# A change to a kernel

A Trainium2 kernel in raw Bass. Each change is traced through the code before it is run; then its result is given, and at the end why.

## The inputs

From the reference program:

~~~python
D_MODEL = 1024
BATCH = 1
SEQ = 1024
DEPTH = 1
CHUNK = 64
NORM_EPS = 1e-6
HG_HEADS = 4
HG_DK = 128
HG_DV = 128
HG_KEY = HG_HEADS * HG_DK
HG_VAL = HG_HEADS * HG_DV
GLA_HEADS = 4
GLA_DK = 64
GLA_DV = 128
GLA_KEY = GLA_HEADS * GLA_DK
GLA_VAL = GLA_HEADS * GLA_DV
GLA_RANK = 16
GLA_TAU = 16.0
ML_HEADS = 4
ML_DK = 64
ML_DV = 128
ML_KEY = ML_HEADS * ML_DK
ML_VAL = ML_HEADS * ML_DV
CONV_K = 4
D_MIX = HG_VAL + GLA_VAL + ML_VAL
SEGMENTS = (
    ("hg_q", HG_KEY), ("hg_f", HG_KEY), ("hg_i", HG_VAL), ("hg_z", HG_VAL),
    ("gla_q", GLA_KEY), ("gla_k", GLA_KEY), ("gla_v", GLA_VAL), ("gla_a", GLA_RANK), ("gla_z", GLA_VAL),
    ("ml_q", ML_KEY), ("ml_k", ML_KEY), ("ml_v", ML_VAL), ("ml_i", ML_HEADS), ("ml_f", ML_HEADS),
    ("ml_o", ML_VAL), ("ml_z", ML_VAL),
)
N_IN = (3 * HG_KEY + HG_VAL) - HG_KEY + HG_VAL + (2 * GLA_KEY + 2 * GLA_VAL + GLA_RANK) + (2 * ML_KEY + 3 * ML_VAL + 2 * ML_HEADS)
_first_inputs = first_inputs
RET_HEADS = 4
def setup_inputs(seed=0):
    out = dict(first_inputs(seed))
    for name, value in second_inputs(seed + 1).items():
        if name != "x":
            out[name + "_2"] = value
    for name, value in third_inputs(seed + 2).items():
        if name != "x":
            out[name + "_3"] = value
    return out
def setup_inputs(seed=0):
    import zlib
    import numpy as np
    out = dict(_drawn_inputs(seed))
    spreads = {}
    factors = {}
    for name, (base, spread) in spreads.items():
        noise = np.random.default_rng([zlib.crc32(name.encode()), seed]).standard_normal(out[name].shape)
        drawn = base * np.exp(spread * noise) if base else spread * noise
        out[name] = jnp.asarray(drawn.astype(out[name].dtype))
    for name, factor in factors.items():
        out[name] = (out[name] * factor).astype(out[name].dtype)
    return out
~~~

## The kernel

This version passes the check below. Parts that the changes do not touch are left out, as marked.

~~~python
from contextlib import ExitStack
import numpy as np
import concourse.bass as bass
from concourse import mybir
from concourse.alu_op_type import AluOpType as ALU
ACT = mybir.ActivationFunctionType
F32 = mybir.dt.float32
U32 = mybir.dt.uint32
P = 128
T = 1024
D = 1024
KD = D // P
C = 128
NCH = T // C
NORM_EPS = 1e-6
LN_EPS = 1e-5
# ... lines 17 to 23 left out
class Chain:
    def __init__(self, eng, sem, base=0):
        self.eng, self.sem, self.base, self.k = eng, sem, base, 0
    def __call__(self, ins):
        self.k += 1
        ins.then_inc(self.sem, 1)
        self.eng.wait_ge(self.sem, self.base + self.k)
    def ends(self, per):
        assert self.k == per, (self.k, per)
# ... lines 33 to 39 left out
def chunks(ap, n=NCH):
    return ap.rearrange("p (c t) -> p c t", c=n)
class Stage:
# ... lines 43 to 54 left out
    def sb(self, name, shape, dt=F32):
        return self.ctx.enter_context(self.nc.sbuf_tensor(f"{self.name}_{name}", shape, dt))
    def sem(self, name):
        self.sems.append(self.nc.alloc_semaphore(f"{self.name}_{name}"))
        return self.sems[-1]
    def block(self):
        block = self.ctx.enter_context(self.nc.Block())
        @block.gpsimd
        def _(pool):
            for s in Stage.ended:
                pool.sem_clear(s)
        return block
class Core:
    pass
def pair(core, n):
    return core.ps[:, n * T:(n + 1) * T]
def project_half(pe, out, w, h, half, m=P, c0=0, nk=KD):
    t = slice(half * 512, half * 512 + 512)
    for k in range(nk):
        ins = pe.matmul(out[0:m, t], w[:, k * P + c0:k * P + c0 + m], h[:, k, t], start=(k == 0), stop=(k == nk - 1))
    return ins
def project_features(pe, out, w, h, m=P, c0=0, nk=KD):
    for half in range(2):
        ins = project_half(pe, out, w, h, half, m, c0, nk)
    return ins
# ... lines 80 to 82 left out
        ins = pe.matmul(o, h[:, k, c * C:c * C + C], w[:, k * P:k * P + P],
                        start=(k == 0), stop=(k == nk - 1 and bias is None))
    if bias is not None:
        ins = pe.matmul(o, ones[0:1, :], bias, start=False, stop=True)
# ... lines 87 to 89 left out
        ins = project_chunk(pe, out, w, h, c, ones, bias, nk)
# ... lines 91 to 100 left out
class Filler:
    def __init__(self, core, st, name, pair_n, wt, first, park, park_first, kinds, ring=2):
        self.core, self.wt, self.first, self.park, self.park_first = core, wt, first, park, park_first
# ... lines 104 to 108 left out
        self.done, self.kept = st.sem(name + "_done"), st.sem(name + "_kept")
    def load(self, sp, u, head=False):
        for i in range(self.n):
            at = (self.first + i) * P if head else sp.snap(u * (self.n * P) + (self.first + i) * P)
            if not head or i >= self.ring:
                sp.wait_ge(self.done, u * self.n + (i + 1 - self.ring))
            src = self.wt[at:at + P, :] if head else self.wt[bass.ds(at, P), :]
            sp.dma_start(self.w[:, i % self.ring, :], src).then_inc(self.loaded[i % self.ring], 16)
    def multiply(self, pe, u, i, part=0, parts=1):
        s, (layout, _, bias) = i % self.ring, self.kinds[i]
# ... lines 119 to 127 left out
        else:
            row = self.core.brow[0:1, bass.ds(u * P + bias, P)]
            for c in range(part * NCH // parts, (part + 1) * NCH // parts):
# ... lines 131 to 136 stand in the diff
        if i >= self.ring:
            act.wait_ge(self.stored[s], u * (16 * self.n // self.ring) + 16 * (i // self.ring))
        kw = {"bias": self.core.col_at(bias, u)} if layout == "features" and bias else {}
# ... lines 140 to 142 left out
        act.dma_start(self.park[bass.ds(at, P), :], self.kept_sb[:, s, :]).then_inc(self.stored[s], 16)
    def begin(self, act):
        act.sem_inc(self.kept, 1)
    def end(self, act, u):
        for s in range(self.ring):
            act.wait_ge(self.stored[s], u * (16 * self.n // self.ring) + 16 * (self.n // self.ring))
def load_input(core, x_dram):
    nc = core.nc
    with Stage(nc, "ldx") as st:
# ... lines 152 to 154 left out
        block = st.block()
        @block.sync
        def _(sp):
            for c in range(NCH):
                if c >= 2:
                    sp.wait_ge(turned, c - 1)
                sp.dma_start(xin[:, c % 2, :], x_dram[c * P:(c + 1) * P, :]).then_inc(loaded[c % 2], 16)
# ... lines 162 to 172 left out
        def _(dve):
# ... lines 174 to 185 stand in the diff
                if k >= 2:
                    act.wait_ge(summed, k - 1)
                act.activation(sq[:, k % 2, :], src[:, k, :], ACT.Square).then_inc(squared, 1)
            act.wait_ge(summed, KD)
            act.activation(rstd[:, :], pair(core, 0), ACT.Sqrt, bias=core.const(eps)).then_inc(rooted, 1)
        @block.tensor
        def _(pe):
            for k in range(KD):
                pe.wait_ge(squared, k + 1)
                for half in range(2):
                    ins = pe.matmul(pair(core, 0)[:, half * 512:half * 512 + 512], core.mean_d[:, :],
                                    sq[:, k % 2, half * 512:half * 512 + 512],
                                    start=(k == 0), stop=(k == KD - 1))
                ins.then_inc(summed, 1)
        @block.vector
        def _(dve):
            dve.wait_ge(rooted, 1)
            step = Chain(dve, normed)
            step(dve.reciprocal(rstd[:, :], rstd[:, :]))
            for k in range(KD):
                dve.scalar_tensor_tensor(dst[:, k, :], src[:, k, :], core.col(gain, k), rstd[:, :],
                                         ALU.mult, ALU.mult)
def out_projection(core, name, y, nk, wt, dst, gate=None):
    with Stage(core.nc, name) as st:
        w = st.sb("w", [P, 2, nk * P])
        loaded = [st.sem("w_loaded0"), st.sem("w_loaded1")]
        done, added = st.sem("projected"), st.sem("added")
        block = st.block()
        @block.sync
        def _(sp):
            for s in range(2):
                sp.dma_start(w[:, s, :], wt[s * P:(s + 1) * P, :]).then_inc(loaded[s], 16)
            with sp.Fori(1, KD // 2) as i:
                for s in range(2):
                    sp.wait_ge(done, 2 * i + (s - 1))
                    sp.dma_start(w[:, s, :], wt[bass.ds(i * (2 * P) + s * P, P), :]).then_inc(loaded[s], 16)
        @block.tensor
        def _(pe):
            with pe.Fori(0, KD // 2) as i:
                for s in range(2):
                    pe.wait_ge(loaded[s], 16 * i + 16)
                    pe.wait_ge(added, 2 * i + (s + 1))
                    project_features(pe, pair(core, s), w[:, s, :], y, nk=nk).then_inc(done, 1)
        @block.vector
        def _(dve):
            dve.sem_inc(added, 2)
            with dve.Fori(0, KD // 2) as i:
                for s in range(2):
                    dve.wait_ge(done, 2 * i + (s + 1))
                    o = dst[:, bass.ds(2 * i + s, 1), :].rearrange("p a t -> p (a t)")
                    dve.tensor_tensor(o, pair(core, s), o, ALU.add).then_inc(added, 1)
# ... lines 237 to 241 left out
        block = st.block()
        @block.tensor
        def _(pe):
            for c in range(NCH):
                if c >= 2:
                    pe.wait_ge(copied, c - 1)
                for k in range(KD):
                    ins = pe.transpose(pair(core, c % 2)[:, k * P:(k + 1) * P],
                                       src[:, k, c * C:(c + 1) * C], core.ident[:, :])
                ins.then_inc(turned, 1)
        @block.vector
        def _(dve):
            for c in range(NCH):
                dve.wait_ge(turned, c + 1)
                if c >= 2:
                    dve.wait_ge(stored[c % 2], 16 * (c // 2))
                dve.tensor_copy(rows[:, c % 2, :], pair(core, c % 2)).then_inc(copied, 1)
        @block.sync
        def _(sp):
            for c in range(NCH):
                sp.wait_ge(copied, c + 1)
                sp.dma_start(out_dram[c * P:(c + 1) * P, :], rows[:, c % 2, :]).then_inc(stored[c % 2], 16)
            for s in range(2):
                sp.wait_ge(stored[s], 16 * (NCH // 2))
# ... lines 266 to 269 left out
def flat(ap):
    return ap.rearrange("p a t -> p (a t)")
def gla_gates(core, wt, tile, w_a2, gl):
    with Stage(core.nc, "glagate") as st:
# ... lines 274 to 277 left out
        w_loaded, a2_loaded, a_done, a_kept, logit_done, mag_ready, softened, dve_step, act_step = (
            st.sem(n) for n in ("w_loaded", "a2_loaded", "a_done", "a_kept", "logit_done", "mag_ready",
                                "softened", "dve_step", "act_step"))
        block = st.block()
        @block.sync
        def _(sp):
            sp.dma_start(w[:, :], wt[tile * P:(tile + 1) * P, :]).then_inc(w_loaded, 16)
            sp.dma_start(wa2[:, :], w_a2).then_inc(a2_loaded, 16)
# ... lines 286 to 323 left out
        dve_step, exped, shifted = st.sem("dve_step"), st.sem("exped"), st.sem("shifted")
        block = st.block()
# ... lines 326 to 338 left out
        def _(act):
            act.wait_ge(shifted, 1)
            act.activation(e[:, :], e[:, :], ACT.Exp).then_inc(exped, 1)
def vector_decay_branch(core, name, nsub, units, wt, first, col_q, col_k, col_z, brow, wcol, y, gl=None):
# ... lines 343 to 353 left out
        att = st.sb("att", [P, nsub, T])
        state = st.sb("state", [P, NCH, nsub * P])
        ktok, sq = qs[:, 0, :], qs[:, 1, :]
        S = {n: st.sem(n) for n in (
            "proj_done", "evacuated", "unit_free", "qk_ready", "gate_ready", "log_ready", "expo_ready", "expd",
            "factors", "level_done", "att_kept", "keys_turned", "keys_kept", "update_done", "state_ready",
            "out_done", "squared", "mean_done", "rooted", "dve_step", "passed")}
        A, B = [pair(core, 0), pair(core, 1)], [pair(core, 2), pair(core, 3)]
# ... lines 362 to 364 left out
        block = st.block()
        @block.sync
        def _(sp):
            load_tiles(sp, core, st, wt, w, loaded, S["proj_done"], first, nt, units)
# ... lines 369 to 490 left out
                    dve.tensor_scalar(k[:, :], b[:, :], -1.0, 1.0, ALU.mult, ALU.add).then_inc(S["gate_ready"], 1)
# ... lines 492 to 540 left out
def ml_gates(core, wt, tile, rows_dram, cols):
    H = 4
# ... lines 543 to 546 left out
        w_loaded, proj_done, mag_ready, softened, b_ready, exped, turned, dve_step, act_step, stored, copied = (
            st.sem(n) for n in ("w_loaded", "proj_done", "mag_ready", "softened", "b_ready", "exped", "turned",
                                "dve_step", "act_step", "stored", "copied"))
        block = st.block()
        @block.sync
        def _(sp):
            sp.dma_start(w[:, :], wt[tile * P:(tile + 1) * P, :]).then_inc(w_loaded, 16)
            sp.wait_ge(exped, 1)
            for n, r in enumerate((b, eb, em)):
                sp.dma_start(rows_dram[n * H:(n + 1) * H, :], r[:, :]).then_inc(stored, 16)
            sp.wait_ge(stored, 48)
# ... lines 558 to 602 left out
def mlstm_branch(core, wt, first, rows_dram, cols, y):
    order = ["q", "k", "v0", "v1", "o0", "o1", "z0", "z1"]
    nt, ring, units, nsub, H = len(order), 4, 2, 2, 4
    colv = cols[:, :].rearrange("p (n c h) -> p n c h", n=3, c=NCH)
    with Stage(core.nc, "ml") as st:
# ... lines 608 to 616 left out
        att = st.sb("att", [P, nsub, T])
# ... lines 618 to 620 left out
        S = {n: st.sem(n) for n in (
            "proj_done", "evacuated", "unit_free", "conv_done", "silu_done", "qk_ready", "expo_ready", "expd",
            "prod_done", "att_ready", "keys_turned", "keys_kept", "update_done", "state_ready", "out_done",
            "h_ready", "squared", "mean_done", "rooted", "dve_step")}
        A, B = [pair(core, 0), pair(core, 1)], [pair(core, 2), pair(core, 3)]
# ... lines 626 to 629 left out
        block = st.block()
# ... lines 631 to 701 left out
        def _(act):
            with act.Fori(0, units) as u:
                for t, what in enumerate(order):
# ... lines 705 to 711 left out
                    else:
                        n = int(what[1])
                        dst = og[:, n, :] if what[0] == "o" else flat(y[:, bass.ds(u * nsub + n, 1), :])
                        ins = act.activation(dst, src, ACT.Sigmoid if what[0] == "o" else ACT.Silu,
                                             bias=core.col_at("ml_" + what[0], u * nsub + n))
# ... lines 717 to 801 left out
def block_1(core, d):
    with Stage(core.nc, "b1") as st:
        core.hT = st.sb("hT", [P, KD, T])
        core.brow = st.sb("brow", [1, 3 * 512])
        y = st.sb("y", [P, 4, T])
        with Stage(core.nc, "b1row") as s2:
            got = s2.sem("brow_loaded")
            block = s2.block()
            @block.sync
            def _(sp):
                sp.dma_start(core.brow[:, :], d["b1_vrow"]).then_inc(got, 16)
                sp.wait_ge(got, 16)
# ... lines 814 to 827 left out
    rms_norm(core, "fin1", core.xT, "final_norm_w", core.xT)
RH, RDK, RDV = 4, 256, 512
CW = 31
# ... lines 831 to 837 stand in the diff
        return s, s + P
    out = []
# ... lines 840 to 849 stand in the diff
    idx = np.arange(C, dtype=f)
    zeta = np.exp(lg[:, None] * (f(C - 1.0) - idx)).astype(f) * f(RDK ** -0.5)
    out = [("norm_gain_2", i["norm_gain_2"][0]), ("conv_b_2", i["conv_dw_b_2"][0]),
# ... lines 853 to 856 left out
def lay_out_2(i, d):
    f = np.float32
    d["w2"] = in_tiles(i["w_in_2"][0], tile_order_2())
    d["wret"] = out_tiles(i["w_ret_proj_2"][0])
    d["wconv"] = out_tiles(i["w_conv_proj_2"][0])
    d["wo2"] = out_tiles(i["w_out_2"][0])
# ... lines 863 to 869 left out
    dec = np.where(diff >= 0, np.exp(lg[:, None, None] * np.maximum(diff, 0)), 0).astype(f) * f(RDK ** -0.5)
# ... lines 871 to 930 stand in the diff
                sp.dma_start(w[:, s, :], wt[s * P:(s + 1) * P, :]).then_inc(w_loaded[s], 16)
                sp.dma_start(sg[:, s, :], gates[(first + s) * P:(first + s + 1) * P, :]).then_inc(g_loaded[s], 16)
            with sp.Fori(1, KD // 2) as i:
                for s in range(2):
                    sp.wait_ge(done, 2 * i + (s - 1))
                    sp.dma_start(w[:, s, :], wt[bass.ds(i * (2 * P) + s * P, P), :]).then_inc(w_loaded[s], 16)
                    sp.wait_ge(added, 2 * i + (s + 1))
# ... lines 938 to 943 stand in the diff
                    pe.wait_ge(added, 2 * i + (s + 1))
                    project_features(pe, pair(core, s), w[:, s, :], y, nk=nk).then_inc(done, 1)
        @block.vector
        def _(dve):
            dve.sem_inc(added, 2)
            with dve.Fori(0, KD // 2) as i:
                step = Chain(dve, dve_step, i * 2)
                for s in range(2):
                    dve.wait_ge(g_loaded[s], 16 * i + 16)
                    dve.wait_ge(done, 2 * i + (s + 1))
                    o = flat(dst[:, bass.ds(2 * i + s, 1), :])
                    if accumulate:
                        step(dve.tensor_tensor(sg[:, s, :], pair(core, s), sg[:, s, :], ALU.mult))
                        dve.tensor_tensor(o, o, sg[:, s, :], ALU.add).then_inc(added, 1)
                    else:
                        dve.tensor_tensor(o, pair(core, s), sg[:, s, :], ALU.mult).then_inc(added, 1)
                step.ends(2 if accumulate else 0)
def retention_branch(core, wt, d):
    order = ["q0", "q1", "k0", "k1", "v0", "v1", "v2", "v3", "g0", "g1", "g2", "g3"]
    nt, ring, units, NV = len(order), 4, RH, RDV // P
    with Stage(core.nc, "ret") as st:
        w = st.sb("w", [P, ring, D])
# ... lines 966 to 973 stand in the diff
        R = st.sb("R", [P, 2, 2 * RDV])
        turn = ktok[:, :, :].rearrange("p c d -> p (c d)").rearrange("p (a t) -> p a t", a=2)
        sq = v[:, :, :, :].rearrange("p c n d -> p (c n d)").rearrange("p (n t) -> p n t", n=NV)
        S = {n: st.sem(n) for n in (
# ... lines 978 to 984 stand in the diff
            sp.dma_start(rope[:, :, :].rearrange("p a t -> p (a t)"), d["c_rope"]).then_inc(S["tables"], 16)
            sp.dma_start(tab[:, :, :, :].rearrange("p a h t -> p (a h t)"), d["c_ret"]).then_inc(S["tables"], 16)
            sp.sem_inc(S["o_free"], 1)
            for t in range(nt):
# ... lines 989 to 994 stand in the diff
            with sp.Fori(1, units) as u:
                for t in range(nt):
                    sp.wait_ge(S["proj_done"], u * nt + (t + 1 - ring))
                    if t == ring:
                        sp.wait_ge(S["o_ready"], u)
                        store(u - 1)
                    sp.dma_start(w[:, t % ring, :], wt[bass.ds(u * (nt * P) + t * P, P), :]).then_inc(loaded[t % ring], 16)
# ... lines 1002 to 1007 stand in the diff
                sp.dma_start(d["o_park"][at:at + P, :], o[:, j, :]).then_inc(S["stored"], 16)
            sp.wait_ge(S["stored"], 16 * NV * units)
        @block.tensor
        def _(pe):
            with pe.Fori(0, units) as u:
                pe.wait_ge(S["unit_free"], u + 1)
                for t, what in enumerate(order):
# ... lines 1015 to 1017 left out
                    project = project_tokens if what[0] == "v" else project_features
                    project(pe, B[t % 2], w[:, t % ring, :], core.hT).then_inc(S["proj_done"], 1)
                pe.wait_ge(S["roped"], u * 2 + 2)
# ... lines 1021 to 1027 stand in the diff
                    for c in range(NCH):
# ... lines 1029 to 1034 stand in the diff
                for c in range(NCH):
                    cs = slice(c * C, c * C + C)
                    if c < NCH - 1:
                        if c >= 2:
                            pe.wait_ge(S["r_ready"], u * (NCH - 1) + (c - 1))
                        for i in range(2):
# ... lines 1041 to 1068 stand in the diff
                    src, n = B[t % 2], int(what[1])
                    if what[0] == "v":
# ... lines 1071 to 1076 left out
                for i in range(2):
                    wait_alone(act, S["keys_turned"], u * 2 + (i + 1), S["passed"])
                    act.activation(ktok[:, :, i * P:(i + 1) * P], chunks(B[i]), ACT.Copy,
# ... lines 1080 to 1092 stand in the diff
            dve.sem_inc(S["unit_free"], 1)
            dve.wait_ge(S["tables"], 32)
            with dve.Fori(0, units) as u:
                step = Chain(dve, S["dve_step"], u * per)
                for n, x in enumerate((q, k)):
# ... lines 1098 to 1101 left out
                    step(dve.tensor_tensor(x[:, 1, :], x[:, 1, :], rope[:, 0, :], ALU.mult))
                    dve.tensor_tensor(x[:, 0, :], x[:, 0, :], turn[:, 0, :], ALU.subtract)
# ... lines 1104 to 1110 stand in the diff
                dve.tensor_tensor(qc, qc, tab[:, 1, bass.ds(u, 1), :].to_broadcast([P, 2 * NCH, C]), ALU.mult) \
                    .then_inc(S["q_decayed"], 1)
                for c in range(NCH - 1):
# ... lines 1114 to 1116 left out
                    else:
                        dve.wait_ge(S["out_done"], u * NCH + c)
                        ins = dve.scalar_tensor_tensor(R[:, (c + 1) % 2, :], R[:, c % 2, :],
                                                       core.col_at("gamma_chunk", u), B[c % 2], ALU.mult, ALU.add)
# ... lines 1121 to 1127 stand in the diff
                for j in range(NV):
                    ins = dve.scalar_tensor_tensor(o[:, j, :], o[:, j, :], core.col_at("ret_gn", u * NV + j),
# ... lines 1130 to 1133 left out
                dve.sem_inc(S["unit_free"], 1)
                step.ends(per)
def conv_branch(core, wt, first, uT, gate):
    nt = 3
    with Stage(core.nc, "conv") as st:
        w = st.sb("w", [P, nt, D])
        loaded = [st.sem(f"w_loaded{t}") for t in range(nt)]
        sg, val = st.sb("sg", [P, T]), st.sb("val", [P, T])
        pad = st.sb("pad", [P, CW - 1 + T])
        proj_done, evacuated, consumed, dve_step = (st.sem(n) for n in ("proj_done", "evacuated", "consumed", "dve_step"))
        block = st.block()
        @block.sync
        def _(sp):
            load_tiles(sp, core, st, wt, w, loaded, proj_done, first, nt, KD)
        @block.tensor
        def _(pe):
            with pe.Fori(0, KD) as u:
                for t in range(nt):
                    pe.wait_ge(loaded[t], 16 * u + 16)
                    pe.wait_ge(evacuated, u * nt + (t + 1))
                    project_features(pe, pair(core, t), w[:, t, :], core.hT).then_inc(proj_done, 1)
# ... lines 1155 to 1178 left out
def conv_norm(core, uT, gate):
    with Stage(core.nc, "cnorm") as st:
        sq, rstd = st.sb("sq", [P, 2, T]), st.sb("rstd", [P, T])
        mean_done, centred, squared, summed, rooted, scaled, activated, dve_step = (
            st.sem(n) for n in ("mean_done", "centred", "squared", "summed", "rooted", "scaled", "activated", "dve_step"))
        block = st.block()
# ... lines 1185 to 1198 left out
        def _(act):
# ... lines 1200 to 1206 left out
            for k in range(KD):
                act.wait_ge(scaled, k + 1)
                act.activation(uT[:, k, :], uT[:, k, :], ACT.Silu, bias=core.col("ln_b_2", k)).then_inc(activated, 1)
        @block.vector
        def _(dve):
            step = Chain(dve, dve_step)
            dve.wait_ge(mean_done, 1)
            for k in range(KD):
                dve.tensor_tensor(uT[:, k, :], uT[:, k, :], pair(core, 0), ALU.subtract).then_inc(centred, 1)
            dve.wait_ge(rooted, 1)
# ... lines 1217 to 1220 left out
            for k in range(KD):
                dve.wait_ge(activated, k + 1)
                dve.tensor_tensor(uT[:, k, :], uT[:, k, :], gate[:, k, :], ALU.mult)
# ... lines 1224 to 1250 stand in the diff
                 ("g_sb", D), ("g_ssd", D), ("g_rw", D)])
SB_TILE, SSD_TILE, SSD_UNIT, RW_LO, RW_TILE, GATE3 = 0, 16, 19, 35, 36, 52
def tile_order_3():
    def tile(name, n):
        s = SEG3[name][0] + n * P
        return s, min(s + P, SEG3[name][1])
# ... lines 1257 to 1278 left out
def lay_out_3(i, d):
# ... lines 1280 to 1285 left out
    same = s // 64 == t // 64
# ... lines 1287 to 1302 stand in the diff
    order = ["q", "k", "v", "g"]
    nt, units = 4, 4
    steps = [(b, sub) for b in reversed(range(NCH)) for sub in range(2)]
    NS = len(steps)
    with Stage(core.nc, "sb") as st:
        w = st.sb("w", [P, nt, D])
        loaded = [st.sem(f"w_loaded{t}") for t in range(nt)]
        q, k = st.sb("q", [P, T]), st.sb("k", [P, T])
        v = st.sb("v", [P, NCH, P])
        neg, soft, keep, later, att = (st.sb(n, [P, 2, T]) for n in ("neg", "soft", "keep", "later", "att"))
        diag = st.sb("diag", [P, 2, C])
        zeros = st.sb("zeros", [P, 512])
        S = {n: st.sem(n) for n in (
            "proj_done", "evacuated", "unit_free", "q_scaled", "z_done", "mag_ready", "softened", "keep_ready",
            "sum_done", "att_expd", "att_ready", "out_done", "dve_step", "act_step")}
        Z, O = [pair(core, 0), pair(core, 1)], pair(core, 2)
        fill = Filler(core, st, "xz", 3, wt, SSD_UNIT, xz_park, 0, [("features", ACT.Copy, None), ("features", ACT.Silu, None)] * 2)
# ... lines 1320 to 1322 left out
        block = st.block()
# ... lines 1324 to 1449 left out
def ssd_gates(core, wt, rows_dram, cols, bt, ct, btok, cb):
    H = SSH
# ... lines 1452 to 1454 left out
        raw, mag, dt, cs, ec, de = (st.sb(n, [H, T]) for n in ("raw", "mag", "dt", "cs", "ec", "de"))
# ... lines 1456 to 1460 left out
        block = st.block()
        @block.sync
        def _(sp):
            for n in range(3):
                sp.dma_start(w[:, n, :], wt[(SSD_TILE + n) * P:(SSD_TILE + n + 1) * P, :]).then_inc(w_loaded, 16)
            sp.wait_ge(exped, 1)
            sp.dma_start(rows_dram[0:H, :], cs[:, :]).then_inc(stored, 16)
            sp.dma_start(rows_dram[H:2 * H, :], ec[:, :]).then_inc(stored, 16)
            sp.wait_ge(stored, 32)
# ... lines 1470 to 1542 left out
def ssd_branch(core, xz_park, rows_dram, cols, ct, btok, cb, y):
    units, per_group, H = 8, 4, SSH
    colv = cols[:, :].rearrange("p (n c h) -> p n c h", n=3, c=NCH)
    with Stage(core.nc, "ssd") as st:
# ... lines 1547 to 1550 left out
        att, cdec = (st.sb(n, [P, 2, T]) for n in ("att", "cdec"))
        state = st.sb("state", [P, NCH, P])
        S = {n: st.sem(n) for n in (
            "unit_done", "out_free", "conv_done", "activated", "expo_ready", "expd", "att_ready",
            "x_turned", "x_ready", "update_done", "state_ready", "out_done", "dve_step")}
        loaded, z_loaded = [st.sem("loaded0"), st.sem("loaded1")], [st.sem("z_loaded0"), st.sem("z_loaded1")]
        A, _, X, U = (pair(core, n) for n in range(4))
        def g_rows(g):
            return slice(g * 64, g * 64 + 64)
        block = st.block()
# ... lines 1561 to 1609 left out
        def _(act):
            with act.Fori(0, units) as u:
                act.wait_ge(S["conv_done"], u + 1)
                act.activation(xs[:, :], xs[:, :], ACT.Silu, bias=core.col_at("ssd_cb", u)).then_inc(S["activated"], 1)
                for sub in range(2):
                    act.wait_ge(S["expo_ready"], u * 2 + (sub + 1))
                    act.activation(att[:, sub, :], att[:, sub, :], ACT.Exp).then_inc(S["expd"], 1)
# ... lines 1617 to 1678 left out
        w_loaded, done, kept, mixed, step_sem, out = (st.sem(n) for n in ("w_loaded", "done", "kept", "mixed", "dve_step", "out"))
        block = st.block()
        @block.sync
        def _(sp):
            sp.dma_start(w[:, :], wt[RW_LO * P:(RW_LO + 1) * P, :]).then_inc(w_loaded, 16)
        @block.tensor
        def _(pe):
            pe.wait_ge(w_loaded, 16)
            project_features(pe, pair(core, 0), w, core.hT).then_inc(done, 1)
        @block.scalar
        def _(act):
            act.wait_ge(done, 1)
            act.activation(raw[:, 1:], pair(core, 0), ACT.Copy).then_inc(kept, 1)
            act.wait_ge(mixed, 1)
            act.activation(lo[0:64, :], lo[0:64, :], ACT.Tanh).then_inc(out, 1)
        @block.vector
        def _(dve):
            step = Chain(dve, step_sem)
            step(dve.memset(raw[:, 0:1], 0.0))
            dve.wait_ge(kept, 1)
            step(dve.tensor_tensor(delta[:, :], raw[:, 0:T], raw[:, 1:], ALU.subtract))
            dve.scalar_tensor_tensor(lo[:, :], delta[:, :], core.col("mu_lo", 0), raw[:, 1:], ALU.mult, ALU.add) \
                .then_inc(mixed, 1)
def rwkv_branch(core, wt, w_up, lo, F, y, gate_park):
    order = ["r", "k", "v", "g"]
    nt, units = 4, 4
# ... lines 1705 to 1722 left out
        S = {n: st.sem(n) for n in (
            "up_loaded", "proj_done", "evacuated", "unit_free", "raw_free", "mixed", "silu_done", "low_done", "low_kept",
            "kk_raw", "squared", "normed", "rooted", "bonus_in", "bonus_done", "cum_ready", "expd", "factors", "turned", "tok_ready",
            "prods", "prods2", "kept", "level_a", "y_done", "y_kept", "xyx", "x_ready", "w_done", "w_kept",
            "u_done", "u_kept", "sa_done", "sa_ready", "m_done", "m_ready", "out_done", "out_kept",
            "mean_done", "centred", "sq2", "var_done", "rooted2", "dve_step", "passed")}
# ... lines 1729 to 2026 left out
def block_3(core, d):
    nc = core.nc
    with Stage(nc, "b3") as st:
# ... lines 2030 to 2033 left out
        with Stage(nc, "consts3") as s2:
            got = s2.sem("consts_loaded")
            block = s2.block()
            @block.sync
            def _(sp):
# ... lines 2039 to 2046 stand in the diff
            rwkv_branch(core, d["w3"], d["w_up"], lo, core.xT, y, d["gate_park"])
            weighted_projection(core, "yrw", y, 4, d["wrw"], d["gate_park"], 2 * KD, core.xT, False)
# ... lines 2049 to 2052 left out
        with Stage(nc, "ssds") as s2:
            y = s2.sb("y", [P, KD, T])
            with Stage(nc, "ssdp") as s3:
                cols = s3.sb("cols", [P, 3 * NCH * SSH])
                bt, ct, btok, cb = (s3.sb("bt", [P, T]), s3.sb("ct", [P, T]), s3.sb("btok", [P, NCH, P]),
                                    s3.sb("cb", [P, 2, T]))
# ... lines 2059 to 2066 stand in the diff
                 ("gla_v", 512), ("gla_a", 16), ("gla_z", 512), ("ml_q", 256), ("ml_k", 256), ("ml_v", 512),
                 ("ml_i", 4), ("ml_f", 4), ("ml_o", 512), ("ml_z", 512)])
def tile_order_1():
    def tile(name, n):
        s = SEG1[name][0] + n * P
        return s, min(s + P, SEG1[name][1])
# ... lines 2073 to 2147 left out
def build(nc, d, out, index, blocks=(1, 2, 3)):
# ... lines 2149 to 2151 left out
    with ExitStack() as ctx:
        core.ps = ctx.enter_context(nc.psum_tensor("ps", [P, 8 * 512], F32))
        core.xT = ctx.enter_context(nc.sbuf_tensor("xT", [P, KD, T], F32))
# ... lines 2155 to 2162 left out
        with Stage(nc, "consts") as st:
            got = st.sem("consts_loaded")
            block = st.block()
            @block.sync
            def _(sp):
                for n in names:
                    sp.dma_start(tiles[n][:, :], d["c_" + n]).then_inc(got, 16)
                sp.dma_start(core.level_mask[:, :, :].rearrange("p l t -> p (l t)"), d["c_level_mask"]).then_inc(got, 16)
                sp.dma_start(core.cols[:, :], d["cols"]).then_inc(got, 16)
                sp.wait_ge(got, 16 * (len(names) + 2))
# ... lines 2173 to 2194 left out
~~~

## The check

Each version is built for the chip and then run in the instruction-level simulator with its race detector on. The run must end, and the outputs must be finite and agree with the reference within bounds. A version can fail by a data race, a semaphore race, a deadlock, NaN or inf, wrong values, a read of memory that it has not written, or a refusal by the build. The simulator fills memory that was never written with NaN and refuses most reads of bytes that still belong to an earlier tile.

## Change 1, to the kernel above

~~~diff
--- before.py
+++ after.py
@@ -131,6 +131,9 @@
                 ins = project_chunk(pe, self.out, w, h, c, self.core.ones, row)
         if part == parts - 1:
             ins.then_inc(self.done, 1)
+    def advance(self, pe, u, begin, end):
+        for n in range(begin, end):
+            self.multiply(pe, u, n // 16, n % 16, 16)
     def keep(self, act, u, i):
         s, (layout, func, bias) = i % self.ring, self.kinds[i]
         act.wait_ge(self.done, u * self.n + (i + 1))
@@ -174,12 +177,18 @@
             for c in range(NCH):
                 dve.wait_ge(turned, c + 1)
                 dve.tensor_copy(core.xT[:, :, c * C:(c + 1) * C], chunks(pair(core, c % 2))).then_inc(kept, 1)
-def rms_norm(core, name, src, gain, dst, eps=NORM_EPS):
+def rms_norm(core, name, src, gain, dst, eps=NORM_EPS, park=None):
     with Stage(core.nc, name) as st:
         sq = st.sb("sq", [P, 2, T])
         rstd = st.sb("rstd", [P, T])
-        squared, summed, rooted, normed = (st.sem(n) for n in ("squared", "summed", "rooted", "normed"))
+        squared, summed, rooted, normed, parked = (st.sem(n) for n in ("squared", "summed", "rooted", "normed", "parked"))
         block = st.block()
+        @block.sync
+        def _(sp):
+            if park is not None:
+                for k in range(KD):
+                    sp.dma_start(park[k * P:(k + 1) * P, :], src[:, k, :]).then_inc(parked, 16)
+                sp.wait_ge(parked, 16 * KD)
         @block.scalar
         def _(act):
             for k in range(KD):
@@ -831,7 +840,7 @@
 SEG2 = segments([("val", D), ("glu", D), ("gate", D), ("q", RH * RDK), ("k", RH * RDK), ("v", RH * RDV),
                  ("rg", RH * RDV), ("ga", D), ("gb", D)])
 RET_TILES = 12
-GB_TILE, CONV_TILE, GA_TILE = RH * RET_TILES, RH * RET_TILES + KD, RH * RET_TILES + KD + 3 * KD
+GATE_TILE, CONV_TILE = RH * RET_TILES, RH * RET_TILES + 2 * KD
 def tile_order_2():
     def tile(name, n):
         s = SEG2[name][0] + n * P
@@ -840,10 +849,10 @@
     for h in range(RH):
         out += [tile("q", 2 * h), tile("q", 2 * h + 1), tile("k", 2 * h), tile("k", 2 * h + 1)]
         out += [tile(n, 4 * h + j) for n in ("v", "rg") for j in range(4)]
-    out += [tile("gb", e) for e in range(KD)]
+    out += [tile(n, e) for n in ("gb", "ga") for e in range(KD)]
     for e in range(KD):
         out += [tile("glu", e), tile("val", e), tile("gate", e)]
-    return out + [tile("ga", e) for e in range(KD)]
+    return out
 def columns_2(i):
     f = np.float32
     lg = np.log1p(-np.exp2(f(-5.0) - np.arange(RH, dtype=f))).astype(f)
@@ -871,60 +880,24 @@
     xi = np.exp(lg[:, None] * (idx + 1)).astype(f)
     d["c_ret"] = np.concatenate([dec.transpose(1, 0, 2).reshape(P, RH * C),
                                  np.broadcast_to(xi.reshape(1, RH * C), (P, RH * C))], 1)
-def gated_projection(core, name, y, nk, wt, wg, first_g, h, dst, accumulate):
-    with Stage(core.nc, name) as st:
-        w, g = st.sb("w", [P, 2, nk * P]), st.sb("g", [P, 2, D])
-        sg = st.sb("sg", [P, 2, T])
-        w_loaded = [st.sem("w_loaded0"), st.sem("w_loaded1")]
-        g_loaded = [st.sem("g_loaded0"), st.sem("g_loaded1")]
-        done, gate_ready, added, dve_step = (st.sem(n) for n in ("projected", "gate_ready", "added", "dve_step"))
-        block = st.block()
-        @block.sync
-        def _(sp):
-            for s in range(2):
-                sp.dma_start(g[:, s, :], wg[(first_g + s) * P:(first_g + s + 1) * P, :]).then_inc(g_loaded[s], 16)
-                sp.dma_start(w[:, s, :], wt[s * P:(s + 1) * P, :]).then_inc(w_loaded[s], 16)
-            with sp.Fori(1, KD // 2) as i:
-                for s in range(2):
-                    sp.wait_ge(done, 2 * i + (s - 1))
-                    sp.dma_start(g[:, s, :], wg[bass.ds(i * (2 * P) + (first_g + s) * P, P), :]).then_inc(g_loaded[s], 16)
-                    sp.dma_start(w[:, s, :], wt[bass.ds(i * (2 * P) + s * P, P), :]).then_inc(w_loaded[s], 16)
-        @block.tensor
-        def _(pe):
-            with pe.Fori(0, KD // 2) as i:
-                for s in range(2):
-                    pe.wait_ge(g_loaded[s], 16 * i + 16)
-                    pe.wait_ge(w_loaded[s], 16 * i + 16)
-                    pe.wait_ge(added, 2 * i + (s + 1))
-                    project_features(pe, pair(core, 2 + s), g[:, s, :], h)
-                    project_features(pe, pair(core, s), w[:, s, :], y, nk=nk).then_inc(done, 1)
-        @block.scalar
-        def _(act):
-            with act.Fori(0, KD // 2) as i:
-                for s in range(2):
-                    act.wait_ge(done, 2 * i + (s + 1))
-                    act.activation(sg[:, s, :], pair(core, 2 + s), ACT.Sigmoid).then_inc(gate_ready, 1)
-        @block.vector
-        def _(dve):
-            dve.sem_inc(added, 2)
-            with dve.Fori(0, KD // 2) as i:
-                step = Chain(dve, dve_step, i * 2)
-                for s in range(2):
-                    dve.wait_ge(gate_ready, 2 * i + (s + 1))
-                    o = flat(dst[:, bass.ds(2 * i + s, 1), :])
-                    if accumulate:
-                        step(dve.tensor_tensor(sg[:, s, :], pair(core, s), sg[:, s, :], ALU.mult))
-                        dve.tensor_tensor(o, o, sg[:, s, :], ALU.add).then_inc(added, 1)
-                    else:
-                        dve.tensor_tensor(o, pair(core, s), sg[:, s, :], ALU.mult).then_inc(added, 1)
-                step.ends(2 if accumulate else 0)
-def weighted_projection(core, name, y, nk, wt, gates, first, dst, accumulate):
+def weighted_projection(core, name, y, nk, wt, gates, first, dst, accumulate, back=None,
+                        y_dram=None):
     with Stage(core.nc, name) as st:
         w, sg = st.sb("w", [P, 2, nk * P]), st.sb("sg", [P, 2, T])
         w_loaded = [st.sem("w_loaded0"), st.sem("w_loaded1")]
         g_loaded = [st.sem("g_loaded0"), st.sem("g_loaded1")]
-        done, added, dve_step = (st.sem(n) for n in ("projected", "added", "dve_step"))
+        done, added, dve_step, back_loaded, y_loaded = (
+            st.sem(n) for n in ("projected", "added", "dve_step", "back_loaded", "y_loaded"))
         block = st.block()
+        @block.scalar
+        def _(act):
+            if y_dram is not None:
+                for n in range(nk):
+                    act.dma_start(y[:, n, :], y_dram[n * P:(n + 1) * P, :]).then_inc(y_loaded, 16)
+            if back is not None:
+                for k in range(KD):
+                    act.dma_start(back[0][:, k, :], back[1][k * P:(k + 1) * P, :]).then_inc(back_loaded, 16)
+                act.wait_ge(back_loaded, 16 * KD)
         @block.sync
         def _(sp):
             for s in range(2):
@@ -938,6 +911,8 @@
                     sp.dma_start(sg[:, s, :], gates[bass.ds(i * (2 * P) + (first + s) * P, P), :]).then_inc(g_loaded[s], 16)
         @block.tensor
         def _(pe):
+            if y_dram is not None:
+                pe.wait_ge(y_loaded, 16 * nk)
             with pe.Fori(0, KD // 2) as i:
                 for s in range(2):
                     pe.wait_ge(w_loaded[s], 16 * i + 16)
@@ -966,8 +941,8 @@
         loaded = [st.sem(f"w_loaded{t}") for t in range(ring)]
         rope = st.sb("rope", [P, 2, T])
         tab = st.sb("tab", [P, 2, RH, C])
-        q, k = st.sb("q", [P, 2, T]), st.sb("k", [P, 2, T])
-        v = st.sb("v", [P, NCH, NV, P])
+        q, k = core.xT[:, 0:2, :], core.xT[:, 2:4, :]
+        v = core.xT[:, 4:8, :].rearrange("p a t -> p (a t)").rearrange("p (c n d) -> p c n d", c=NCH, n=NV)
         g, o = st.sb("g", [P, NV, T]), st.sb("o", [P, NV, T])
         att = st.sb("att", [P, T])
         ktok = st.sb("ktok", [P, NCH, RDK])
@@ -978,7 +953,10 @@
             "tables", "proj_done", "evacuated", "unit_free", "roped", "prod_done", "att_ready", "q_decayed",
             "keys_turned", "keys_kept", "update_done", "r_ready", "out_done", "o_kept", "mean_done", "centred",
             "squared", "var_done", "rooted", "o_ready", "stored", "o_free", "dve_step", "passed")}
-        A, B = [pair(core, 0), pair(core, 1)], [pair(core, 2), pair(core, 3)]
+        A, B = pair(core, 0), [pair(core, 2), pair(core, 3)]
+        fill = Filler(core, st, "gates", 1, wt, GATE_TILE, d["gate_park"], 0, [("features", ACT.Sigmoid, None)] * (2 * KD // units))
+        cut = [8, 24]
+        per_chunk_parts = (cut[1] - cut[0]) // NCH
         block = st.block()
         @block.sync
         def _(sp):
@@ -989,6 +967,7 @@
                 if t >= ring:
                     sp.wait_ge(S["proj_done"], t + 1 - ring)
                 sp.dma_start(w[:, t % ring, :], wt[t * P:(t + 1) * P, :]).then_inc(loaded[t % ring], 16)
+            fill.load(sp, 0, True)
             def store(u):
                 for j in range(NV):
                     sp.dma_start(d["o_park"][bass.ds(u * (NV * P) + j * P, P), :], o[:, j, :]).then_inc(S["stored"], 16)
@@ -1002,6 +981,7 @@
                 stored = sp.snap(u * (16 * NV))
                 sp.wait_ge(S["stored"], stored)
                 sp.sem_inc(S["o_free"], 1)
+                fill.load(sp, u)
             sp.wait_ge(S["o_ready"], units)
             for j in range(NV):
                 at = ((units - 1) * NV + j) * P
@@ -1021,7 +1001,7 @@
                 for c in range(NCH):
                     cs = slice(c * C, c * C + C)
                     for i in range(2):
-                        ins = pe.matmul(A[0][:, cs], k[:, i, cs], q[:, i, cs], start=(i == 0), stop=(i == 1))
+                        ins = pe.matmul(A[:, cs], k[:, i, cs], q[:, i, cs], start=(i == 0), stop=(i == 1))
                 ins.then_inc(S["prod_done"], 1)
                 pe.wait_ge(S["evacuated"], u * nt + nt)
                 for i in range(2):
@@ -1029,6 +1009,7 @@
                         cs = slice(c * C, c * C + C)
                         ins = pe.transpose(B[i][:, cs], k[:, i, cs], core.ident[:, :])
                     ins.then_inc(S["keys_turned"], 1)
+                fill.advance(pe, u, 0, cut[0])
                 pe.wait_ge(S["keys_kept"], u * 2 + 2)
                 pe.wait_ge(S["att_ready"], u + 1)
                 pe.wait_ge(S["q_decayed"], u + 1)
@@ -1041,28 +1022,31 @@
                             ins = pe.matmul(B[c % 2][:, i * RDV:(i + 1) * RDV], ktok[:, c, i * P:(i + 1) * P],
                                             v[:, c, :, :].rearrange("p n d -> p (n d)"), start=True, stop=True)
                         ins.then_inc(S["update_done"], 1)
+                    fill.advance(pe, u, cut[0] + c * per_chunk_parts, cut[0] + (c + 1) * per_chunk_parts)
                     if c >= 2:
                         pe.wait_ge(S["o_kept"], u * NCH + (c - 1))
                     if c >= 1:
                         pe.wait_ge(S["r_ready"], u * (NCH - 1) + c)
                     for j in range(NV):
-                        dst = A[0][:, (c % 2) * 512 + j * P:(c % 2) * 512 + (j + 1) * P]
+                        dst = A[:, (c % 2) * 512 + j * P:(c % 2) * 512 + (j + 1) * P]
                         ins = pe.matmul(dst, v[:, c, j, :], att[:, cs], start=True, stop=(c == 0))
                         if c >= 1:
                             for i in range(2):
                                 ins = pe.matmul(dst, R[:, c % 2, i * RDV + j * P:i * RDV + (j + 1) * P],
                                                 q[:, i, cs], start=False, stop=(i == 1))
                     ins.then_inc(S["out_done"], 1)
-                for src, ready, n, done in ((o, "o_kept", NCH, "mean_done"), (sq, "squared", 1, "var_done")):
+                for src, ready, n, done, end in ((o, "o_kept", NCH, "mean_done", 3 * 16), (sq, "squared", 1, "var_done", 4 * 16)):
                     pe.wait_ge(S[ready], u * n + n)
                     for half in range(2):
                         for j in range(NV):
-                            ins = pe.matmul(A[1][:, half * 512:half * 512 + 512], core.mean_v[:, :],
+                            ins = pe.matmul(A[:, half * 512:half * 512 + 512], core.mean_v[:, :],
                                             src[:, j, half * 512:half * 512 + 512],
                                             start=(j == 0), stop=(j == NV - 1))
                     ins.then_inc(S[done], 1)
+                    fill.advance(pe, u, cut[1] if n > 1 else 3 * 16, end)
         @block.scalar
         def _(act):
+            fill.begin(act)
             with act.Fori(0, units) as u:
                 for t, what in enumerate(order):
                     act.wait_ge(S["proj_done"], u * nt + (t + 1))
@@ -1080,13 +1064,19 @@
                                    scale=core.col_at("zeta", u)).then_inc(S["keys_kept"], 1)
                 act.wait_ge(S["o_free"], u + 1)
                 for c in range(NCH):
+                    if c == (16 - cut[0]) // per_chunk_parts - 1:
+                        fill.keep(act, u, 0)
                     act.wait_ge(S["out_done"], u * NCH + (c + 1))
-                    src = A[0][:, (c % 2) * 512:(c % 2) * 512 + 512].rearrange("p (n t) -> p n t", n=NV)
+                    src = A[:, (c % 2) * 512:(c % 2) * 512 + 512].rearrange("p (n t) -> p n t", n=NV)
                     act.activation(o[:, :, c * C:c * C + C], src, ACT.Copy).then_inc(S["o_kept"], 1)
+                fill.keep(act, u, 1)
                 act.wait_ge(S["centred"], u + 1)
                 act.activation(sq, o[:, :, :], ACT.Square).then_inc(S["squared"], 1)
+                fill.keep(act, u, 2)
                 act.wait_ge(S["var_done"], u + 1)
-                act.activation(att[:, :], A[1], ACT.Sqrt, bias=core.const(LN_EPS)).then_inc(S["rooted"], 1)
+                act.activation(att[:, :], A, ACT.Sqrt, bias=core.const(LN_EPS)).then_inc(S["rooted"], 1)
+                fill.keep(act, u, 3)
+                fill.end(act, u)
         @block.vector
         def _(dve):
             per = 2 * 2 + 2
@@ -1104,7 +1094,7 @@
                     dve.tensor_tensor(x[:, 1, :], x[:, 1, :], turn[:, 1, :], ALU.add).then_inc(S["roped"], 1)
                     dve.wait_ge(S["roped"], u * 2 + (n + 1))
                 dve.wait_ge(S["prod_done"], u + 1)
-                dve.tensor_tensor(chunks(att[:, :]), chunks(A[0]),
+                dve.tensor_tensor(chunks(att[:, :]), chunks(A),
                                   tab[:, 0, bass.ds(u, 1), :].to_broadcast([P, NCH, C]), ALU.mult) \
                     .then_inc(S["att_ready"], 1)
                 qc = q[:, :, :].rearrange("p a (c t) -> p (a c) t", t=C)
@@ -1121,7 +1111,7 @@
                     ins.then_inc(S["r_ready"], 1)
                     dve.wait_ge(S["r_ready"], u * (NCH - 1) + (c + 1))
                 dve.wait_ge(S["mean_done"], u + 1)
-                dve.tensor_tensor(o[:, :, :], o[:, :, :], A[1].unsqueeze(1).to_broadcast([P, NV, T]), ALU.subtract) \
+                dve.tensor_tensor(o[:, :, :], o[:, :, :], A.unsqueeze(1).to_broadcast([P, NV, T]), ALU.subtract) \
                     .then_inc(S["centred"], 1)
                 dve.wait_ge(S["rooted"], u + 1)
                 step(dve.reciprocal(att[:, :], att[:, :]))
@@ -1224,27 +1214,20 @@
 def block_2(core, d):
     with Stage(core.nc, "b2") as st:
         core.hT = st.sb("hT", [P, KD, T])
-        rms_norm(core, "rms2", core.xT, "norm_gain_2", core.hT)
+        rms_norm(core, "rms2", core.xT, "norm_gain_2", core.hT, park=d["x_park"])
+        mixed = core.xT
         retention_branch(core, d["w2"], d)
-        mixed = st.sb("mixed", [P, KD, T])
         with Stage(core.nc, "retout") as s2:
             o = s2.sb("o", [P, RH * RDV // P, T])
-            with Stage(core.nc, "oload") as s3:
-                got = s3.sem("o_loaded")
-                block = s3.block()
-                @block.sync
-                def _(sp):
-                    for n in range(RH * RDV // P):
-                        sp.dma_start(o[:, n, :], d["o_park"][n * P:(n + 1) * P, :]).then_inc(got, 16)
-                    sp.wait_ge(got, 16 * (RH * RDV // P))
-            gated_projection(core, "yb", o, RH * RDV // P, d["wret"], d["w2"], GB_TILE, core.hT, mixed, False)
+            weighted_projection(core, "yb", o, RH * RDV // P, d["wret"], d["gate_park"], 0, mixed, False, y_dram=d["o_park"])
         with Stage(core.nc, "convs") as s2:
             uT, gate = s2.sb("uT", [P, KD, T]), s2.sb("gate", [P, KD, T])
             conv_branch(core, d["w2"], CONV_TILE, uT, gate)
             conv_norm(core, uT, gate)
-            gated_projection(core, "ya", uT, KD, d["wconv"], d["w2"], GA_TILE, core.hT, mixed, True)
-        out_projection(core, "o2", mixed, KD, d["wo2"], core.xT)
-    rms_norm(core, "fin2", core.xT, "final_gain_2", core.xT)
+            weighted_projection(core, "ya", uT, KD, d["wconv"], d["gate_park"], KD, mixed, True,
+                                back=(core.hT, d["x_park"]))
+        out_projection(core, "o2", mixed, KD, d["wo2"], core.hT)
+        rms_norm(core, "fin2", core.hT, "final_gain_2", core.xT)
 SBW, SSH, RWW = 512, 16, 512
 SEG3 = segments([("sb_q", SBW), ("sb_k", SBW), ("sb_v", SBW), ("sb_g", SBW), ("z", D), ("xs", D), ("bm", P), ("cm", P),
                  ("dt", SSH), ("r", RWW), ("k", RWW), ("v", RWW), ("rw_g", RWW), ("lo", P),
@@ -1287,16 +1270,6 @@
     d["c_mat3"] = np.concatenate([same, same / 64.0, s >= t], 1).astype(np.float32)
     level0 = level_masks()[:, 0, :]
     d["c_mask3"] = np.concatenate([s < t, s <= t, level0.T], 1).astype(np.float32)
-def park(core, src, dram, back=False):
-    with Stage(core.nc, "unpark" if back else "park") as st:
-        moved = st.sem("moved")
-        block = st.block()
-        @block.sync
-        def _(sp):
-            for k in range(KD):
-                a, b = dram[k * P:(k + 1) * P, :], src[:, k, :]
-                sp.dma_start(*((b, a) if back else (a, b))).then_inc(moved, 16)
-            sp.wait_ge(moved, 16 * KD)
 def spans(lo):
     return [(max(lo, h * 512), h * 512 + 512) for h in range(2) if lo < h * 512 + 512]
 def stick_breaking_branch(core, wt, y, xz_park):
@@ -2039,8 +2012,7 @@
                 sp.dma_start(mats[:, :, :].rearrange("p a b -> p (a b)"), d["c_mat3"]).then_inc(got, 16)
                 sp.dma_start(masks[:, :, :].rearrange("p a b -> p (a b)"), d["c_mask3"]).then_inc(got, 16)
                 sp.wait_ge(got, 32)
-        rms_norm(core, "rms3", core.xT, "norm_g_3", core.hT)
-        park(core, core.xT, d["x_park"])
+        rms_norm(core, "rms3", core.xT, "norm_g_3", core.hT, park=d["x_park"])
         with Stage(nc, "rws") as s2:
             y, lo = s2.sb("y", [P, 4, T]), s2.sb("lo", [P, T])
             rwkv_low_rank(core, d["w3"], lo)
@@ -2059,8 +2031,8 @@
                 ssd_gates(core, d["w3"], d["ssd_rows"], cols, bt, ct, btok, cb)
                 ssd_branch(core, d["xz_park"], d["ssd_rows"], cols, ct, btok, cb, y)
             rms_norm(core, "rms_ssd", y, "ssd_ng", y)
-            weighted_projection(core, "yssd", y, KD, d["wssd"], d["gate_park"], KD, core.xT, True)
-        park(core, core.hT, d["x_park"], back=True)
+            weighted_projection(core, "yssd", y, KD, d["wssd"], d["gate_park"], KD, core.xT, True,
+                                back=(core.hT, d["x_park"]))
         out_projection(core, "o3", core.xT, KD, d["wo3"], core.hT)
         rms_norm(core, "fin3", core.hT, "final_g_3", core.xT)
 SEG1 = segments([("hg_q", 512), ("hg_f", 512), ("hg_i", 512), ("hg_z", 512), ("gla_q", 256), ("gla_k", 256),
~~~

### Trace

1. Diff, in order.
 - `Filler.advance`: sixteenths of tiles over `multiply`.
 - `rms_norm`: optional sync DMAs of `src` to `park`, semaphore `parked`.
 - Tile order: `GATE_TILE` 48, gb, ga, then `CONV_TILE` 64.
 - `gated_projection` removed; `weighted_projection` gains `back` and `y_dram` DMAs on the scalar queue.
 - Retention: `q`, `k`, `v` move into `core.xT`; `A` becomes pair 0 only; a Filler takes pair 1 (banks 2, 3), with `load`, `advance`, `keep`, `end`.
 - `block_2`: `mixed = core.xT`, x restored into `core.hT`, final norm from `hT` to `xT`.
 - `block_3`: both `park` stages folded into neighbours.

2. `rms_norm` park. Does a write to `src` meet the DMA read? Both parked calls have src `xT` and dst `hT`; the squares go to `sq`. Eight DMAs give 128 and `sp.wait_ge(parked, 16 * KD)` holds the block open. Calls with src equal to dst (`fin1`, `rms_ssd`) pass no park.

3. Tile indices. `out` after retention has 48 tiles; gb sits at 48..55, ga at 56..63, conv from 64. `GATE_TILE` = 48 and `CONV_TILE` = 48 + 16 = 64 agree. The filler has 2*8//4 = 4 tiles per unit over four units, 16 in all, parked from row tile 0. `yb` reads from 0 (gb) and `ya` from `KD` (ga), the same pairing as the old `GB_TILE` and `GA_TILE`. Block 3 already reads `gate_park` from tile 16 for eight tiles, so it holds at least 24.

4. `weighted_projection`, `y_dram`. Sixteen DMAs write `o` in `yb`; PE waits `16 * nk` = 256 before its first matmul. The only reader of `y` is PE. The full total is awaited, which matters because the Trainium skill's DMA page says partial counts on a shared semaphore name no landed bytes. `o_park` was finished by the retention's `sp.wait_ge(S["stored"], 16 * NV * units)`, that is 256.

5. `back`. Who reads `core.hT` while the scalar queue overwrites it? In `ya` PE reads `uT` and `w`, the vector engine reads `sg` and `xT`; in `yssd` likewise `y`, `sg`, `xT`. The old gate matmul on `h` is gone. `act.wait_ge(back_loaded, 16 * KD)` completes the write before `o2` or `o3` reads it.

6. Data flow in block 2. x is parked, retention scratches `xT`, `yb` writes all eight k of `xT` with `accumulate` False, `ya` adds, `o2` adds `wo2` times `xT` onto restored x in `hT`, and `fin2` normalises `hT` into `xT`. Conv still sees the normed `hT`, since the restore starts only in `ya`. Values agree with the old flow.

7. Operand views. `core.xT[:, 4:8, :]` is 4096 contiguous elements, split c=8, n=4, d=128; `sq` views the same bytes, as before. `q` is `[P, 2, T]`, and `p a (c t) -> p (a c) t` merges because a's step is T. `q`, `k`, `v` are written by evacuation before use each unit. Space: minus 32 KiB for q, k, v; the filler's two-slot ring and kept buffer add about 16 KiB.

8. `A` shared by four uses. Products go to banks 0, 1; DVE masks them, and PE waits `att_ready` before outputs. Outputs alternate banks 0 and 1 under `o_kept`. The mean matmul now overwrites them: it waits `o_kept` >= u*8+8, so ACT has copied chunk 7. The variance matmul overwrites the mean: it waits `squared`, which follows `centred`, signalled by the DVE read of `A`. Next unit's projections wait `unit_free` >= u+2, incremented after DVE passed `rooted`, the ACT read of `A`; products come later still. No two engines meet in banks 0, 1.

9. Advance coverage. `cut` = [8, 24], `per_chunk_parts` = 2. Parts 0..7, then c=0: 8, 9; c=3: 14, 15; c=4: 16, 17; c=7: 22, 23; after the mean 24..47; after the variance 48..63. Four tiles of 16, none skipped. The split of a features tile inside `multiply` is in left-out lines; the sixteen matmuls of one such tile allow sixteen parts, but those lines are not shown.

10. Could PE and ACT lock on `kept` and `done`? `keep(act, u, 0)` runs at c = (16-8)//2-1 = 3, after ACT kept chunks 0..2. Part 15 is issued at c=3 before PE's wait for `o_kept` 8u+2, already met. Part 16 at c=4 needs tile 0 kept, and ACT does that before waiting for chunk 3. Tile 1 ends at part 31 after the mean; `keep(1)` follows chunk 7 and needs nothing later. Tile 2 needs that keep and finishes at part 47. ACT meanwhile waits `centred`, fed by `mean_done`, incremented before this advance. `keep(2)` waits tile 2, and PE's wait on `squared` needs only the Square in front of it. `var_done` is incremented before parts 48..63, and ACT does `keep(2)` before waiting for it. `keep(3)` and `end` close the unit.

11. Loader order. Head: all 12 retention tiles, then filler tiles 0, 1 freely, 2 after `done` 1, 3 after `done` 2. PE reaches part 31 of unit 0 with weights already loaded and `o_free` at 1, so SP is released. For u=1: the 12 loads, `stored` 64, `o_free`, then the filler waits 3, 4, 5, 6: slot 0 last held tile 2 (count 3), slot 1 tile 3 (count 4). PE's parts 0..7 of unit 1 need that load, which waits for nothing PE does later in the unit. u=3 waits 11, 12, 13, 14. SP then stores the final `o` after `o_ready` 4.

12. Kept slots: for i=2, 3 the wait is u*32+16; each slot makes two DMAs per unit, and `end` waits u*32+32. Unit 1 therefore starts with both slots free, and the counts are unambiguous. The kept buffer's write-to-DMA order lies in left-out lines of the class.

13. Empty bodies: `yrw` gives `weighted_projection` a scalar function issuing nothing, and unparked norms an empty sync one. The printed lines show no dependence on them; the Trainium skill does not say how the builder treats these.

14. Block 3: `x_park` was read back under `back_loaded` in block 2 before the parked norm rewrites it. `rwkv_branch` receives `core.xT` only after `rms3` ends with `parked` at 128.

15. Forecast: no fault appears. The riskiest new access is the mean matmul into pair 0 over freshly read chunk outputs, closed by `pe.wait_ge(S[ready], u * n + n)`. The residual doubt is the unseen part handling in `multiply` with 16 parts.

Verdict before the run: it passes the check (chance of passing: 85 in 100).

### Result

The version passed the check.

## Why change 1 passed

A near version deadlocked:

~~~text
DeadlockException: Deadlock detected!
simulate(): machine quiescent with 5 timeline(s) still parked — deadlock:
  Core 0: PE waits for ACT, ACT waits for SP, SP waits for PE.
  The program has branches, so an instruction said to be still to come may never run.
  Core 0: PE is stuck at I-4478 (RegisterAlu, just before kernel.py:1032): ret_o_kept (Sem250) is 8 and must be >= 9. ACT I-4764 (Activation, kernel.py:1071) adds 1 on each pass of its loop, and ACT is stuck in that loop at I-12118; 7 more instructions would add to it.
[cut]
~~~

From that version to this one:

~~~diff
--- before.py
+++ after.py
@@ -979,8 +979,8 @@
                         store(u - 1)
                     sp.dma_start(w[:, t % ring, :], wt[bass.ds(u * (nt * P) + t * P, P), :]).then_inc(loaded[t % ring], 16)
-                fill.load(sp, u)
                 stored = sp.snap(u * (16 * NV))
                 sp.wait_ge(S["stored"], stored)
                 sp.sem_inc(S["o_free"], 1)
+                fill.load(sp, u)
             sp.wait_ge(S["o_ready"], units)
             for j in range(NV):
~~~

The fragile place is the sync queue's order in the retention loop. `fill.load(sp, u)` waits on `done` at `u * self.n + (i + 1 - self.ring)`: 3, 4, 5, 6 for u = 1. The value 5 is the first tile of unit 1, complete at part 15. PE issues that part at c = 3, since the advances there cover parts 14 and 15.

ACT, however, must pass `act.wait_ge(S["o_free"], u + 1)`, here 2, before it keeps chunk 0. PE at c = 2 needs `o_kept` 1 * 8 + 1 = 9. In this version `sp.sem_inc(S["o_free"], 1)` stands before `fill.load(sp, u)`, and its own wait, `stored` 64, needs only the output of unit 0. ACT is therefore released before SP can block on `done` 5.

The near version puts the load first. SP stops at `done` 5, ACT at `o_free` 2 and PE at c = 2. The message prints this ring, "PE waits for ACT, ACT waits for SP, SP waits for PE", with `ret_o_kept` at 8 and 9 required. The part printed does not name the semaphores on which ACT and SP wait. In the retention code the only semaphore that SP raises and ACT waits on is `o_free`, and PE has finished the projections of unit 1, so SP's wait for PE can only be the filler's `done`. The rule comes from the code: each queue's waits run in program order. Unit 0 escapes because `o_free` is raised before `fill.load(sp, 0, True)`.

On a chip. No chip run of this version is shown, and a pass in the simulator leaves that open.

The trace in hindsight. The forecast was right. Step 11 decides it: it lists `stored` 64, `o_free`, then the filler waits 3, 4, 5, 6, all of which recount correctly. It closes only the load that parts 0..7 need, and never says that wait 5 depends on ACT having passed `o_free` 2. Step 10 examines PE against ACT and leaves `o_free` out, and step 15 ranks the mean matmul as riskiest, so the real risk is only partly closed.

Step 9 rests on the unseen part split in `multiply`, step 12 on the unseen start of the kept buffer's use, step 7 on unseen filler sizes, and step 10 on an unseen PE wait for `kept`. The pass settles the doubts of steps 9 and 13 for the simulator.

To carry over. When a prefetch with ring waits is added to a queue that also releases another engine, take the prefetch's largest wait in a later loop trip. Check that the work behind it does not need a release standing further down the same queue.
